# A change to a kernel

A Trainium2 kernel in raw Bass. Each change is traced through the code before it is run; then its result is given, and at the end why.

## The inputs

From the reference program:

~~~python
D_MODEL = 1024
BATCH = 1
SEQ = 128
DEPTH = 2
DEC_BATCH = 1
DEC_SEQ = 512
PAST_LEN = 128
GRID_W = 64
HEAD_DIM = 64
BRANCH_W = 256
N_BRANCH = 4
CHUNK = 128
GMLP_GROUPS = 4
CONV_W = 31
RWKV_HEADS = 4
N_DIR = 2
DECAY_LORA = 64
ICL_LORA = 64
GATE_LORA = 128
ATT_HEADS = 4
KV_HEADS = 2
Q_PER_KV = ATT_HEADS // KV_HEADS
WINDOW = 128
BLOCK = 128
ROPE_BASE = 10000.0
ATT_SCALE = HEAD_DIM ** -0.5
NEG_INF = -1e30
N_GROUPS = 4
EXPERTS_PER_GROUP = 4
N_EXPERTS = N_GROUPS * EXPERTS_PER_GROUP
TOP_K = 2
EXPERT_FF = 256
N_MOD = 6
RMS_EPS = 1e-6
LN_EPS = 1e-5
GN_EPS = 64e-5
SPLIT_SIZES = (BRANCH_W, BRANCH_W, BRANCH_W, BRANCH_W, BRANCH_W, BRANCH_W, BRANCH_W, N_DIR * DECAY_LORA, N_DIR * ICL_LORA, GATE_LORA, ATT_HEADS * HEAD_DIM, KV_HEADS * HEAD_DIM, KV_HEADS * HEAD_DIM)
IN_COLS = sum(SPLIT_SIZES)
kernel_name = 'hybrid_prefix_diffusion_step'
~~~

The reference program's inputs, by name, type and shape:

~~~text
x_prompt: float32 [1, 128, 1024]
x_sample: float32 [1, 512, 1024]
cache_k: float32 [1, 2, 128, 2, 64]
cache_v: float32 [1, 2, 128, 2, 64]
state_rwkv: float32 [1, 2, 2, 4, 64, 64]
c: float32 [1, 1024]
c_ctx: float32 [1024]
norm1_g: float32 [2, 1024]
norm2_g: float32 [2, 1024]
final_norm_g: float32 [1024]
w_mod: float32 [2, 1024, 6144]
b_mod: float32 [2, 6144]
w_in: float32 [2, 1024, 2688]
gmlp_ln_g: float32 [2, 256]
gmlp_ws: float32 [2, 4, 128, 128]
gmlp_bs: float32 [2, 4, 128]
conv_w: float32 [2, 31, 256]
conv_b: float32 [2, 256]
conv_ln_g: float32 [2, 256]
conv_ln_b: float32 [2, 256]
rwkv_w0: float32 [2, 2, 256]
rwkv_w2: float32 [2, 2, 64, 256]
rwkv_a0: float32 [2, 2, 256]
rwkv_a2: float32 [2, 2, 64, 256]
rwkv_g2: float32 [2, 128, 256]
rwkv_kk: float32 [2, 256]
rwkv_ka: float32 [2, 256]
rwkv_rk: float32 [2, 4, 64]
rwkv_lnx_g: float32 [2, 256]
rwkv_lnx_b: float32 [2, 256]
attn_sink: float32 [2, 4]
w_gate: float32 [2, 1024, 4096]
b_gate: float32 [2, 4096]
w_branch: float32 [2, 4, 256, 1024]
w_out: float32 [2, 1024, 1024]
w_rg: float32 [2, 1024, 4]
b_rg: float32 [2, 4]
w_re: float32 [2, 1024, 16]
b_re: float32 [2, 16]
w_e_gate: float32 [2, 16, 1024, 256]
w_e_up: float32 [2, 16, 1024, 256]
w_e_down: float32 [2, 16, 256, 1024]
~~~

## The kernel

This version passes the check below. Parts that the changes do not touch are left out, as marked.

~~~python
from contextlib import ExitStack
import numpy as np
# ... lines 3 to 8 stand in the diff
P = 128
D = 1024
DEPTH = 2
KT = D // P
NB = 5
LAT = NB - 1
TOK = NB * P
W = 256
FT = W // P
HD = 64
NE = 16
FF = 256
TAPS = 31
PAD = TAPS // 2
# ... lines 23 to 28 stand in the diff
SLOTS_MOD, SLOTS_IN, SLOTS_BEHIND, SLOTS_BACK, SLOTS_OUT, SLOTS_UP, SLOTS_DOWN = 4, 6, 16, KT, 2, NE, 8
AT_IN = SLOTS_MOD
AT_BEHIND = AT_IN + SLOTS_IN
# ... lines 32 to 39 stand in the diff
STAGES = 4
STEPS = [(0, 0), (1, 4), (2, 3), (3, 2), (4, 1)]
CONV_PARTS, STEP_PARTS = 22, 26
RMS_EPS, LN_EPS, GN_EPS = 1e-6, 1e-5, 64e-5
NEG = -1e30
SCALE = HD ** -0.5
def parts_behind():
    parts, turn = [], None
    for n in range(SLOTS_BEHIND // 2 * 9):
        bank = 6 + n % 2
        if n % 9 == 0:
            i = SLOTS_MOD + n // 9
            parts += [("rows", i, 0, bank), ("rows", i, 1, bank)]
            turn = ("cols", i, 0, bank)
            if len(parts) == CONV_PARTS - 1:
                parts.append(turn)
                turn = None
        else:
            i = n // 9 * 8 + n % 9 - 1
            parts += [("gate", i, 0, bank), ("gate", i, 1, bank)]
            if turn:
                parts.append(turn)
                turn = None
    return parts
PARTS = parts_behind()
assert len(PARTS) == CONV_PARTS + STEP_PARTS * 5
def closed(n):
    return n + (n < len(PARTS) and PARTS[n][2])
def counted(what, n):
    return sum(p[0] == what and (p[2] == 1 or what == "cols") for p in PARTS[:n])
def fields(sizes):
    at, out = 0, {}
    for name, n in sizes:
        out[name] = (at, n)
        at += n
    return out, at
COLS, NCOLS = fields([("norm1", KT), ("norm2", KT), ("bmod", 48), ("bgate", 32), ("gmlp_bs", 4), ("conv_w", FT * TAPS),
# ... lines 77 to 80 left out
FIX, NFIX = fields([("ident", P), ("cos", LAT * HD), ("sin", LAT * HD), ("band", 3 * P), ("iota", 4)])
SCANF, NSCANF = fields([("incl", 2 * P), ("excl", 2 * P), ("halves", 2)])
SCANB, NSCANB = fields([("gram", 4 * P), ("lev", (LEVELS - 1) * 2 * P), ("lev0", 4 * P)])
PER = {
# ... lines 85 to 89 left out
    **{name: 2 for name in ("ssq_done", "mod_scale_done", "mrow_mm", "mrow_done")},
    "xn_done": 2 * NB, "hT_mm": 2 * KT, "hT_act": KT, "hT_dve": KT,
# ... lines 92 to 97 left out
    "t_done": len(STEPS) * LEVELS,
    "var_ready": 5 + len(STEPS), "std_ready": 5 + len(STEPS),
    "slot_loaded": 16 * SLOTS // RING,
    **{name: MODS for name in ("mod_mm", "mod_rows", "modT_mm", "modc_done")},
# ... lines 102 to 112 stand in the diff
        self.layer, self.seen = 0, {}
    def value(self, name, k):
        return self.layer * PER[name] + k + (1 if name == "x_done" else 0)
    def next(self, name, n=1):
        self.seen[name] = self.seen.get(name, 0) + n
        return self.value(name, self.seen[name])
    def load(self, u):
        return self.layer * PER["slot_loaded"] + 16 * (u // RING + 1)
def build(nc, a):
    ctx = ExitStack()
    with ctx:
        def sb(name, cols, dt=F32):
            return ctx.enter_context(nc.sbuf_tensor(name, [P, cols], dt))
        def sem(name):
            return ctx.enter_context(nc.semaphore(name))
        slot_loaded = [sem(f"slot{u}_loaded") for u in range(RING)]
# ... lines 129 to 134 left out
        cb_done = sem("cb_done")
        cb_mm = sem("cb_mm")
# ... lines 137 to 145 left out
        down_mm = sem("down_mm")
        dve_chain = sem("dve_chain")
        egate_mm = sem("egate_mm")
# ... lines 149 to 161 left out
        glu_done = sem("glu_done")
        gmlp_mm = sem("gmlp_mm")
        gramB_mm = sem("gramB_mm")
        gramK_mm = sem("gramK_mm")
# ... lines 166 to 173 stand in the diff
        mix_done = sem("mix_done")
        modT_mm = sem("modT_mm")
        mod_mm = sem("mod_mm")
        mod_rows = sem("mod_rows")
        mod_scale_done = sem("mod_scale_done")
        modc_done = sem("modc_done")
        mrow_done = sem("mrow_done")
        mrow_mm = sem("mrow_mm")
# ... lines 182 to 198 left out
        router_mm = sem("router_mm")
# ... lines 200 to 206 left out
        silu_done = sem("silu_done")
# ... lines 208 to 222 left out
        up_mm = sem("up_mm")
# ... lines 224 to 228 left out
        wb0_loaded = sem("wb0_loaded")
        wb1_loaded = sem("wb1_loaded")
        wout_mm = sem("wout_mm")
        x_back = sem("x_back")
# ... lines 233 to 238 stand in the diff
        y_mm = sem("y_mm")
        y_stored = sem("y_stored")
        z_act = sem("z_act")
        z_dve = sem("z_dve")
# ... lines 243 to 250 stand in the diff
        fix = sb("fix", NFIX)
        scanf = sb("scan_sums", NSCANF)
        scanb = sb("scan_masks", NSCANB)
        mbc_t = sb("mod_rows", 2 * D)
        modc_t = sb("mod_cols", 96)
        sml = sb("small", 640)
        ps = ctx.enter_context(nc.psum_tensor("ps", [P, 4096], F32))
        x = Xt[:, :].rearrange("p (b d) -> p b d", b=NB)
        h = Ht[:, :].rearrange("p (k t) -> p k t", k=KT)
        def bank(b, n=512):
            return ps[:, b * 512:b * 512 + n]
# ... lines 262 to 264 left out
        def row(name):
            o, n = ROWS[name]
            return rows[:, o:o + n]
# ... lines 268 to 270 left out
        ident = fixed("ident")
        zab = arena[:, 0:NB * 1024].rearrange("p (b c) -> p b c", b=NB)
        zc = arena[:, 5120:5120 + NB * 768].rearrange("p (b c) -> p b c", b=NB)
        zl = arena[:, 8960:8960 + NB * 384].rearrange("p (b c) -> p b c", b=NB)
        lorT = arena[:, 8960:8960 + 3 * TOK].rearrange("p (g t) -> p g t", g=3)
        zd = arena[:, 10880:10880 + NB * 512].rearrange("p (b c) -> p b c", b=NB)
        brT = arena[:, 13440:13440 + 8 * TOK].rearrange("p (k t) -> p k t", k=8)
        stage = arena[:, 18560:18560 + STAGES * HALF].rearrange("p (i t) -> p i t", i=STAGES)
# ... lines 279 to 285 stand in the diff
        qT = Xt[:, 1920:1920 + 2 * TOK].rearrange("p (g t) -> p g t", g=2)
        kTz = Xt[:, 3200:3200 + 2 * (P + TOK)].rearrange("p (g t) -> p g t", g=2)
        sc = arena[:, 0:2048].rearrange("p (h s) -> p h s", h=4)
        pT = arena[:, 2048:4096].rearrange("p (s h q) -> p s h q", s=4, h=4)
        ropet = mbc_t[:, 0:LAT * 384].rearrange("p (b c) -> p b c", b=LAT)
# ... lines 291 to 293 left out
        Tm = arena[:, 0:1024].rearrange("p (g t) -> p g t", g=8)
        TT = arena[:, 1024:2048].rearrange("p (g t) -> p g t", g=8)
        Xm = arena[:, 2048:3072].rearrange("p (g t) -> p g t", g=8)
        ar = arena[:, 3072:5120].rearrange("p (g r e t) -> p g r e t", g=4, r=2, e=2)
        bT = arena[:, 10880:10880 + 512].rearrange("p (g t) -> p g t", g=4)
        kT = arena[:, 11392:11392 + 512].rearrange("p (g t) -> p g t", g=4)
        sw = arena[:, 11904:11904 + 512].rearrange("p (d c) -> p d c", d=2)
        aa = arena[:, 12416:12416 + 512].rearrange("p (d c) -> p d c", d=2)
        kks = arena[:, 12928:12928 + 512].rearrange("p (d c) -> p d c", d=2)
        rt = mbc_t[:, 0:512].rearrange("p (d c) -> p d c", d=2)
        at_ = mbc_t[:, 512:1024].rearrange("p (d c) -> p d c", d=2)
        bt = mbc_t[:, 1024:1536].rearrange("p (d c) -> p d c", d=2)
        kt_ = mbc_t[:, 1536:2048].rearrange("p (d c) -> p d c", d=2)
# ... lines 307 to 314 stand in the diff
        def small(n):
            off[0] += n
            assert off[0] <= 640
# ... lines 318 to 325 left out
        S = sb("scan_state", 256)[:, :].rearrange("p (g v) -> p g v", g=4)
# ... lines 327 to 332 left out
        gsel = small(20).rearrange("p (b e) -> p b e", b=NB)
        t16 = small(80).rearrange("p (b g e) -> p b g e", b=NB, g=4)
        ein = small(20).rearrange("p (b e) -> p b e", b=NB)
# ... lines 336 to 345 stand in the diff
        def slot(u):
            return ring[:, (u % RING) * SLOT:(u % RING + 1) * SLOT].rearrange("p (k c) -> p k c", k=KT)
        def over(ap, at, n):
            v = ap.unsqueeze(at)
            return v.broadcast_to([n if i == at else c for i, c in enumerate(v.shape)])
        block = ctx.enter_context(nc.Block())
        def z_copies(g, copy):
            j, b = g // NB, g % NB
            parts = {0: [(0, 512, zab, 0)], 1: [(0, 512, zab, 512)], 2: [(0, 512, zc, 0)],
# ... lines 355 to 360 left out
        def _(sp):
            now = Place()
            def load(u):
                if AT_BACK <= u < AT_OUT:
                    return sp.dma_start(ring[:, (u % RING) * SLOT:(u % RING) * SLOT + 4 * TOK], gates_dram[u - AT_BACK])
                at = u if u < AT_BACK else u - SLOTS_BACK
                src = a["stream"][bass.ds(now.layer * (SLOTS - SLOTS_BACK) + at, 1)].rearrange("o p c -> (o p) c")
                return sp.dma_start(ring[:, (u % RING) * SLOT:(u % RING + 1) * SLOT], src)
            for u in range(RING):
                load(u).then_inc(slot_loaded[u], 16)
            with sp.Fori(0, DEPTH) as layer:
                now.layer = layer
                u = RING
                for _ in range(SLOTS_MOD):
                    sp.wait_ge(mod_mm, now.next("mod_mm"))
                    load(u).then_inc(slot_loaded[u % RING], 16)
                    u += 1
                for _ in range(SLOTS_IN):
                    sp.wait_ge(z_mm, now.next("z_mm", 2 * NB))
                    load(u).then_inc(slot_loaded[u % RING], 16)
                    u += 1
                for f in range(KT):
                    sp.wait_ge(mod_mm, now.next("mod_mm"))
                    load(u).then_inc(slot_loaded[u % RING], 16)
                    u += 1
                    for i in range(8 * f, 8 * f + 8):
                        sp.wait_ge(sig_done, now.next("sig_done", 2))
                        at = i % 8 * HALF
                        sp.dma_start(gates_dram[f, :, at:at + HALF], stage[:, i % STAGES]).then_inc(gates_kept[i % STAGES], 16)
                    if u >= AT_BACK:
                        for i in range(STAGES):
                            sp.wait_ge(gates_kept[i], now.value("gates_kept", 16 * 2 * (u - AT_BACK + 1)))
                            sp.sem_inc(waits_settled, 1)
                    load(u).then_inc(slot_loaded[u % RING], 16)
                    u += 1
                for f in range(KT):
                    sp.wait_ge(mix_done, now.next("mix_done", 4))
                    sp.sem_inc(waits_settled, 1)
                    if u < AT_OUT:
                        for i in range(STAGES):
                            sp.wait_ge(gates_kept[i], now.value("gates_kept", 16 * 2 * (u - AT_BACK + 1)))
                            sp.sem_inc(waits_settled, 1)
                    load(u).then_inc(slot_loaded[u % RING], 16)
                    u += 1
                for _ in range(SLOTS_OUT):
# ... lines 406 to 417 stand in the diff
                sp.wait_ge(slot_loaded[u], 16 * (DEPTH * SLOTS // RING + 1))
        @block.gpsimd
        def _(pool):
# ... lines 421 to 426 left out
            with pool.Fori(0, DEPTH) as layer:
                now.layer = layer
                pool.wait_ge(x_done, now.value("x_done", 0))
                pick = bass.ds(layer, 1)
                pool.sem_inc(waits_settled, 1)
                pool.dma_start(cols[:, :], a["cols"][pick].rearrange("o p c -> (o p) c")).then_inc(params_loaded, 16)
                pool.dma_start(rows[:, :], a["rows"][pick].rearrange("o p c -> (o p) c").broadcast_to([P, NROWS])).then_inc(params_loaded, 16)
                pool.wait_ge(x_kept, now.next("x_kept", 16))
                pool.wait_ge(xn_done, now.value("xn_done", NB))
                pool.sem_inc(waits_settled, 1)
# ... lines 437 to 440 left out
                pool.sem_inc(waits_settled, 1)
# ... lines 442 to 444 left out
                pool.sem_inc(waits_settled, 1)
# ... lines 446 to 449 left out
                pool.sem_inc(waits_settled, 1)
# ... lines 451 to 454 left out
                pool.sem_inc(waits_settled, 1)
                nc.gpsimd.memset(ar[0:64, :, 1], 0.0)
                nc.gpsimd.memset(ar[64:128, :, 0], 0.0).then_inc(scan_ready, 1)
                for s, blocks in enumerate(STEPS):
# ... lines 459 to 468 left out
                    if s == 0:
                        pool.wait_ge(state_ready, now.next("state_ready"))
                        pool.sem_inc(waits_settled, 1)
# ... lines 472 to 474 left out
                pool.wait_ge(brT_done, now.next("brT_done"))
                pool.sem_inc(waits_settled, 1)
                wbranch = a["wbranch"][pick].rearrange("o p c -> (o p) c")
# ... lines 478 to 483 stand in the diff
            yv = arena[:, 0:NB * D].rearrange("p (b d) -> p b d", b=NB)
            pool.dma_start(a["y_prompt"], yv[:, 0]).then_inc(y_stored, 16)
            pool.dma_start(a["y_sample"].rearrange("(b p) d -> p b d", p=P), yv[:, 1:NB]).then_inc(y_stored, 16)
            pool.wait_ge(y_stored, 32)
        @block.tensor
        def _(pe):
            now = Place()
            def mm(out, lhsT, rhs, start=True, stop=True):
                return nc.tensor.matmul(out, lhsT, rhs, start=start, stop=stop)
            def transpose(out, in_):
                return nc.tensor.transpose(out, in_, ident)
            def h_transposes():
                pe.wait_ge(xn_done, now.next("xn_done", NB))
                for f in range(KT):
                    if f >= 4:
                        if f % 2 == 0:
                            pe.wait_ge(hT_act, now.next("hT_act"))
                        else:
                            pe.wait_ge(hT_dve, now.next("hT_dve"))
# ... lines 503 to 505 left out
                pe.wait_ge(hT_act, now.next("hT_act", 2))
                pe.wait_ge(hT_dve, now.next("hT_dve", 2))
# ... lines 508 to 512 left out
            def mod_row_products(j0):
                for g in range(2):
                    for f in range(KT):
                        ins = mm(ps[:, 2048 + g * D + f * P:2048 + g * D + (f + 1) * P],
                                 modc[:, j0 + f, g:g + 1].broadcast_to([P, P]), ident)
                ins.then_inc(mrow_mm, 1)
# ... lines 519 to 522 left out
            def mod_columns(i, bk):
                pe.wait_ge(mod_rows, now.value("mod_rows", i + 1))
# ... lines 525 to 527 left out
            def bank_left(what, i):
                if what == "rows":
                    pe.wait_ge(sig_done, now.value("sig_done", 2 * (8 * (i - SLOTS_MOD) - 1)))
                elif i % 8 == 1:
                    pe.wait_ge(modc_done, now.value("modc_done", SLOTS_MOD + i // 8 + 1))
                elif i >= 2:
                    pe.wait_ge(sig_done, now.value("sig_done", 2 * (i - 1)))
            def behind(lo, hi):
                for what, i, part, bk in PARTS[lo:hi]:
# ... lines 537 to 542 left out
                    if part == 0:
                        pe.wait_ge(slot_loaded[u % RING], now.load(u))
# ... lines 545 to 550 left out
                    else:
                        n, at = i % 8 // 2, i % 2 * HALF
# ... lines 553 to 556 left out
            with pe.Fori(0, DEPTH) as layer:
                now.layer = layer
                pe.wait_ge(x_done, now.value("x_done", 0))
                pe.wait_ge(slot_loaded[0], now.load(0))
                mod_rows_products(0, 0, 4, range(KT)).then_inc(mod_mm, 1)
                for i in range(1, SLOTS_MOD):
                    pe.wait_ge(slot_loaded[i % RING], now.load(i))
# ... lines 564 to 566 left out
                pe.wait_ge(modc_done, now.value("modc_done", SLOTS_MOD))
                h_transposes()
                for j in range(SLOTS_IN):
                    u = AT_IN + j
                    n = 512 if j < SLOTS_IN - 1 else P
                    pe.wait_ge(slot_loaded[(u) % RING], now.load(u))
# ... lines 573 to 599 left out
                for b in range(NB):
                    at = 0 if b == 0 else LAT_OUT + (b - 1) * P
# ... lines 602 to 605 left out
                pe.wait_ge(sig_done, now.value("sig_done", 2 * 8))
                pe.wait_ge(modc_done, now.value("modc_done", SLOTS_MOD + 2))
# ... lines 608 to 616 left out
                for b in range(NB):
                    lo, hi = (0, 0) if b == 0 else (max(1, b - 1), min(LAT, b + 1))
# ... lines 619 to 649 left out
                for s, blocks in enumerate(STEPS):
# ... lines 651 to 674 left out
                    for half, src, made in ((0, bT, gramB_mm), (2048, kT, gramK_mm)):
                        if made is gramK_mm:
                            pe.wait_ge(sig_done, now.value("sig_done", 2 * counted("gate", closed(part + 12))))
                            pe.wait_ge(mod_rows, now.value("mod_rows", SLOTS_MOD + counted("rows", closed(part + 12))))
                            pe.wait_ge(modc_done, now.value("modc_done", SLOTS_MOD + counted("cols", closed(part + 12))))
# ... lines 680 to 683 left out
                        ins.then_inc(made, 1)
# ... lines 685 to 737 left out
                pe.wait_ge(sig_done, now.value("sig_done", 2 * PIECES))
                pe.wait_ge(modc_done, now.value("modc_done", MODS))
# ... lines 740 to 743 left out
                for f in range(KT):
                    if f == 1:
                        pe.wait_ge(wb1_loaded, now.next("wb1_loaded", 16))
                    for n in range(4):
                        unit = 4 * f + n
                        if unit == 2:
                            pe.wait_ge(mrow_done, now.next("mrow_done"))
# ... lines 751 to 758 left out
                for c in range(SLOTS_OUT):
                    pe.wait_ge(slot_loaded[(AT_OUT + c) % RING], now.load(AT_OUT + c))
                    for b in range(NB):
                        g = c * NB + b
                        if g >= 8:
                            pe.wait_ge(xo_done, now.next("xo_done"))
                        for k in range(KT):
                            ins = mm(bank(g % 8), mixT[:, k, b * P:(b + 1) * P], slot(AT_OUT + c)[:, k, :], k == 0, k == KT - 1)
                        ins.then_inc(wout_mm, 1)
                pe.wait_ge(xo_done, now.next("xo_done", 8))
                h_transposes()
                router = col("router").rearrange("p (k e) -> p k e", k=KT)
                for b in range(NB):
# ... lines 772 to 816 stand in the diff
            A = nc.scalar.activation
            def squares():
                for b in range(NB):
                    ins = A(xn[:, b, :], x[:, b, :], ACT.Square, accum_out=ssq[:, b:b + 1])
                ins.then_inc(ssq_done, 1)
            def root(ap):
                act.wait_ge(var_ready, now.next("var_ready"))
                A(ap, ap, ACT.Sqrt).then_inc(std_ready, 1)
            def h_scaled(b_at):
                for f in range(0, KT, 2):
# ... lines 827 to 831 left out
                    A(h[:, f, P:TOK], ps[:, o + P:o + TOK], ACT.Identity, bias=modc[:, b_at + f, 1:2],
                                     scale=A1[:, f, 1:2]).then_inc(hT_act, 1)
# ... lines 834 to 839 left out
            def mod_row_out(i, bk):
                act.wait_ge(mod_mm, now.value("mod_mm", i + 1))
                nc.scalar.copy(mod_row, bank(bk)[0:2, :]).then_inc(mod_rows, 1)
            def mod_column_out(i, bk):
                act.wait_ge(modT_mm, now.value("modT_mm", i + 1))
# ... lines 845 to 847 left out
            def behind_out(lo, hi):
                for what, i, part, bk in PARTS[lo:hi]:
# ... lines 850 to 853 left out
                    elif what == "gate" and part:
                        f, n = i // 8, i % 8 // 2
                        act.wait_ge(gate_mm, now.value("gate_mm", 2 * (i + 1)))
                        if i >= STAGES:
                            act.wait_ge(gates_kept[i % STAGES], now.value("gates_kept", 16 * (i // STAGES)))
# ... lines 859 to 861 left out
            A(cS, cS, ACT.Silu).then_inc(silu_c_done, 1)
            with act.Fori(0, DEPTH) as layer:
                now.layer = layer
                act.wait_ge(x_done, now.value("x_done", 0))
# ... lines 866 to 873 left out
                for g in range(0, 30, 2):
                    act.wait_ge(z_mm, now.next("z_mm", 2))
                    z_copies(g, nc.scalar.copy).then_inc(z_act, 1)
# ... lines 877 to 879 left out
                A(zab[:, :, 0:512], zab[:, :, 0:512], ACT.Gelu_apprx_tanh).then_inc(gelu_done, 1)
                A(zab[:, :, 768:1024], zab[:, :, 768:1024], ACT.Sigmoid).then_inc(bsig_done, 1)
                A(zl[:, :, 256:384], zl[:, :, 256:384], ACT.Sigmoid)
                A(zl[:, :, 0:128], zl[:, :, 0:128], ACT.Tanh).then_inc(lora_done, 1)
# ... lines 884 to 894 left out
                A(zab[:, :, 512:768], zab[:, :, 512:768], ACT.Silu).then_inc(oB_done, 1)
# ... lines 896 to 901 left out
                nc.scalar.copy(kTz[64:128, 1, P:P + TOK], ps[64:128, 2048:2048 + TOK]).then_inc(qT_done, 1)
                for b in range(NB):
# ... lines 904 to 907 left out
                    A(snk, snk, ACT.Exp).then_inc(probs_done, 1)
# ... lines 909 to 913 left out
                for s, blocks in enumerate(STEPS):
# ... lines 915 to 917 left out
                    A(aa, aa, ACT.Sigmoid).then_inc(wa_done, 1)
# ... lines 919 to 923 left out
                    A(gm.rearrange("p g e -> p (g e)"), bank(4, 8), ACT.Exp).then_inc(exp_done, 1)
# ... lines 925 to 930 left out
                    nc.scalar.copy(bT, bank(2).rearrange("p (g t) -> p g t", g=4)).then_inc(tildeT_act, 1)
                    behind_out(part + 10, part + 14)
                    for lev in range(LEVELS - 1):
                        act.wait_ge(x_mm, now.next("x_mm"))
                        nc.scalar.copy(Xm.rearrange("p g t -> p (g t)"), ps[:, 0:1024]).then_inc(xm_done, 1)
                        behind_out(part + 14 + 2 * lev, part + 16 + 2 * lev)
                    act.wait_ge(u_mm, now.next("u_mm"))
                    nc.scalar.copy(ub.rearrange("p g v -> p (g v)"), bank(2)).then_inc(u_done, 1)
# ... lines 939 to 942 left out
                act.wait_ge(mrow_mm, now.next("mrow_mm"))
                nc.scalar.copy(mrow[:, 0, :], ps[:, 2048:3072])
                nc.scalar.copy(mrow[:, 1, :], ps[:, 3072:4096]).then_inc(mrow_done, 1)
                act.wait_ge(xo_done, now.next("xo_done", 10))
# ... lines 947 to 972 stand in the diff
            ins.then_inc(final_sums, 1)
            act.wait_ge(final_var, 1)
            A(rstd, rstd, ACT.Sqrt).then_inc(final_std, 1)
        @block.vector
        def _(dve):
# ... lines 978 to 989 left out
            def h_scaled(b_at):
                for f in range(1, KT, 2):
# ... lines 992 to 994 left out
                    V.tensor_scalar(h[:, f, P:TOK], ps[:, o + P:o + TOK], A1[:, f, 1:2],
                                                   modc[:, b_at + f, 1:2], ALU.mult, ALU.add).then_inc(hT_dve, 1)
# ... lines 997 to 1000 left out
            def layer_stats(src):
# ... lines 1002 to 1005 left out
                dve.sem_inc(waits_settled, 1)
# ... lines 1007 to 1033 left out
            V.memset(stats, 0.0).then_inc(x_done, 1)
            with dve.Fori(0, DEPTH) as layer:
# ... lines 1036 to 1038 left out
                dve.wait_ge(modc_done, now.next("modc_done", SLOTS_MOD))
# ... lines 1040 to 1098 left out
                for b in range(NB):
                    lo, hi = (0, 0) if b == 0 else (max(1, b - 1), min(LAT, b + 1))
# ... lines 1101 to 1132 left out
                for s, blocks in enumerate(STEPS):
# ... lines 1134 to 1206 left out
                    V.tensor_tensor(Tm, Tm, over(ident, 1, 8), ALU.add).then_inc(t_done, 1)
                    for lev in range(LEVELS - 1):
# ... lines 1209 to 1212 left out
                        V.tensor_tensor(TT, TT, ps[:, 2048:3072].rearrange("p (g t) -> p g t", g=8), ALU.subtract).then_inc(t_done, 1)
# ... lines 1214 to 1248 left out
                V.tensor_tensor(y20, y20, over(gst, 2, HD), ALU.subtract).then_inc(dve_chain, 1)
# ... lines 1250 to 1274 left out
                for unit in range(4 * KT):
                    f, n = unit // 4, unit % 4
                    u = AT_BACK + f
                    if n == 0:
                        dve.wait_ge(slot_loaded[u % RING], now.load(u))
# ... lines 1280 to 1282 left out
                    if n == 0:
                        V.tensor_tensor(mixT[:, f, :], gate, ps[:, o:o + TOK], ALU.mult).then_inc(mix_done, 1)
                    else:
                        V.tensor_tensor(gate, gate, ps[:, o:o + TOK], ALU.mult).then_inc(dve_chain, 1)
# ... lines 1287 to 1289 left out
                dve.wait_ge(mrow_done, now.next("mrow_done"))
                dve.wait_ge(x_back, now.next("x_back", 16))
                def add_to_x(g):
                    c, b = g // NB, g % NB
                    acc, xv = bank(g % 8), x[:, b, c * 512:(c + 1) * 512]
                    V.tensor_tensor(acc, acc, mrow[:, 0 if b == 0 else 1, c * 512:(c + 1) * 512], ALU.mult).then_inc(dve_chain, 1)
                    dve.wait_ge(dve_chain, now.next("dve_chain"))
                    return V.tensor_tensor(xv, xv, acc, ALU.add)
                for g in range(10):
                    dve.wait_ge(wout_mm, now.next("wout_mm"))
                    add_to_x(g).then_inc(xo_done, 1)
                dve.wait_ge(xo_done, now.next("xo_done", 10))
                x_scaled()
                dve.wait_ge(modc_done, now.next("modc_done", MODS - SLOTS_MOD))
                mod_scale(4 * KT, "norm2")
                h_scaled(3 * KT)
                dve.wait_ge(router_mm, now.next("router_mm"))
# ... lines 1307 to 1323 left out
                V.tensor_tensor(ein[:, :, 0], m2_, m1, ALU.subtract).then_inc(route_max, 1)
# ... lines 1325 to 1339 left out
                V.memset(comb, 0.0).then_inc(dve_chain, 1)
                dve.wait_ge(dve_chain, now.next("dve_chain"))
                for b in range(NB):
# ... lines 1343 to 1365 stand in the diff
            dve.wait_ge(final_std, 1)
            V.reciprocal(rstd, rstd).then_inc(final_chain, 1)
            dve.wait_ge(final_chain, 1)
            dve.wait_ge(final_g_loaded, 16)
            for b in range(NB):
                ins = V.scalar_tensor_tensor(xn[:, b, :], x[:, b, :], rstd[:, b:b + 1], arena[:, 10240:10240 + D],
                                             ALU.mult, ALU.mult)
            ins.then_inc(final_done, 1)
def shape_constants():
    t = np.arange(P)
    fix = np.zeros((P, NFIX), np.float32)
    o = FIX["ident"][0]
    fix[:, o:o + P] = np.eye(P)
    half = HD // 4
# ... lines 1380 to 1394 left out
    s_, t_ = t[:, None], t[None, :]
    rate = -np.exp(-0.5)
    for d in range(2):
        lead = (s_ < 64) if d == 0 else (s_ >= 64)
        up, before = (s_ <= t_, s_ < t_) if d == 0 else (s_ >= t_, s_ > t_)
# ... lines 1400 to 1421 left out
def kernel(**inputs):
    import concourse.bacc as bacc
    from concourse.bass_utils import run_bass_kernel_spmd
    i = {k: np.asarray(v) for k, v in inputs.items()}
    L = DEPTH
    def tiles(w, n=512):
        v = w.reshape(L, -1, P, w.shape[-1] // n, n)
        return v.transpose(0, 3, 2, 1, 4).reshape(L, v.shape[3], P, -1)
    q0 = 2176
    order = np.concatenate([np.arange(q0), *[q0 + hd * HD + np.arange(HD) for hd in (0, 2, 1, 3)], np.arange(q0 + W, 2688)])
# ... lines 1432 to 1442 stand in the diff
        return v.reshape(L, -1, P).transpose(0, 2, 1)
    def diagonal(w):
        z = np.zeros((L, 2, 64, 2, W), np.float32)
        for d in range(2):
            z[:, d, :, d] = w[:, d]
        return z.reshape(L, P, 2 * W)
    cols = {
        "norm1": vec(i["norm1_g"]), "norm2": vec(i["norm2_g"]), "bmod": vec(i["b_mod"]), "bgate": vec(i["b_gate"]),
        "gmlp_bs": i["gmlp_bs"].transpose(0, 2, 1),
        "conv_w": i["conv_w"].reshape(L, TAPS, FT, P).transpose(0, 3, 2, 1).reshape(L, P, -1),
        "conv_b": vec(i["conv_b"]), "wsT": i["gmlp_ws"].transpose(0, 3, 1, 2).reshape(L, P, 4 * P),
# ... lines 1454 to 1458 left out
    rows = {
# ... lines 1460 to 1487 left out
~~~

## The check

Each version is built for the chip and then run in the instruction-level simulator with its race detector on. The run must end, and the outputs must be finite and agree with the reference within bounds. A version can fail by a data race, a semaphore race, a deadlock, NaN or inf, wrong values, a read of memory that it has not written, or a refusal by the build. The simulator fills memory that was never written with NaN and refuses most reads of bytes that still belong to an earlier tile.

## Change 1, to the kernel above

~~~diff
--- before.py
+++ after.py
@@ -3,6 +3,7 @@
 import concourse.bass as bass
 from concourse import mybir
 F32 = mybir.dt.float32
+F32R = mybir.dt.float32r
 ALU = mybir.AluOpType
 ACT = mybir.ActivationFunctionType
 AX = mybir.AxisListType
@@ -23,6 +24,7 @@
 LINE = PAD + P + PAD + LAT * P + PAD
 OUTS = LINE - 2 * PAD
 LAT_OUT = P + PAD
+EG = NE // 4
 LEVELS = 7
 SLOT = KT * 512
 MODS = 12
@@ -32,8 +34,8 @@
 AT_BACK = AT_BEHIND + SLOTS_BEHIND
 AT_OUT = AT_BACK + SLOTS_BACK
 AT_UP = AT_OUT + SLOTS_OUT
-AT_DOWN = AT_UP + SLOTS_UP
-SLOTS = AT_DOWN + SLOTS_DOWN
+SLOTS = AT_UP + SLOTS_UP + SLOTS_DOWN
+HALVES = 2 * (SLOTS_UP + SLOTS_DOWN)
 RING = 2
 HALF = TOK // 2
 PIECES = KT * 4 * 2
@@ -102,11 +104,13 @@
     "gate_mm": 2 * PIECES, "sig_done": 2 * PIECES, "gates_kept": 16 * PIECES // STAGES,
     "z_mm": 2 * SLOTS_IN * NB, "z_act": SLOTS_IN * NB // 2, "z_dve": SLOTS_IN * NB // 2,
     "proj_mm": KT * 4, "mix_done": KT * 4,
-    "wout_mm": SLOTS_OUT * NB, "xo_done": SLOTS_OUT * NB, "down_mm": SLOTS_DOWN, "x_done": 2 * NB,
+    "wout_mm": SLOTS_OUT * NB, "xo_done": SLOTS_OUT * NB, "down_mm": SLOTS_DOWN * NB, "xe_done": 6 * NB,
+    "hhi_done": 1, "hlo_done": 1, **{name: HALVES for name in ("hi_done", "lo_done", "half_used")},
+    "x_done": 2 * NB,
     **{name: NE for name in ("cb_mm", "cb_done")},
     **{name: NE * 4 for name in ("egate_mm", "up_mm", "silu_done", "hid_done")},
     "params_loaded": 2 * 16, "x_kept": 16, "cache_out": 2 * 16, "state_stored": 16, "x_back": 16, "wb0_loaded": 16, "wb1_loaded": 16,
-    "dve_chain": 291,
+    "dve_chain": 291 + 2 * 4 * NE + 3 * 2 * NB,
 }
 class Place:
     def __init__(self):
@@ -166,8 +170,13 @@
         hT_act = sem("hT_act")
         hT_dve = sem("hT_dve")
         hT_mm = sem("hT_mm")
+        half_used = sem("half_used")
+        hhi_done = sem("hhi_done")
+        hi_done = sem("hi_done")
         hid_done = sem("hid_done")
+        hlo_done = sem("hlo_done")
         keys_ready = sem("keys_ready")
+        lo_done = sem("lo_done")
         lorT_done = sem("lorT_done")
         lorT_mm = sem("lorT_mm")
         lora_done = sem("lora_done")
@@ -233,6 +242,7 @@
         x_done = sem("x_done")
         x_kept = sem("x_kept")
         x_mm = sem("x_mm")
+        xe_done = sem("xe_done")
         xm_done = sem("xm_done")
         xn_done = sem("xn_done")
         xo_done = sem("xo_done")
@@ -243,8 +253,11 @@
         z_mm = sem("z_mm")
         waits_settled = sem("waits_settled")
         Xt = sb("x", NB * D)
+        h_at = nc.sbuf_base
         Ht = sb("h", KT * TOK)
+        ring_at = nc.sbuf_base
         ring = sb("ring", RING * SLOT)
+        arena_at = nc.sbuf_base
         arena = sb("arena", 20480)
         cols = sb("cols", NCOLS)
         rows = sb("rows", NROWS)
@@ -279,7 +292,14 @@
         xn = arena[:, 0:NB * D].rearrange("p (b d) -> p b d", b=NB)
         wb = arena[:, 0:8192].rearrange("p (f n k c) -> p f n k c", f=KT, n=4, k=2)
         mixT = arena[:, 8192:8192 + KT * TOK].rearrange("p (k t) -> p k t", k=KT)
-        hid = arena[:, :].rearrange("p (k t) -> p k t", k=32)
+        def split(name, at, n):
+            return nc.alloc_sbuf_tensor_at(name, [P, n], F32R, offset=at)
+        w_hi = split("w_hi", arena_at, SLOT)[:, :]
+        w_lo = split("w_lo", ring_at, RING * SLOT)[:, :]
+        h_hi = split("h_hi", arena_at + 4 * 5120, KT * TOK)[:, :].rearrange("p (k t) -> p k t", k=KT)
+        h_lo = split("h_lo", h_at, KT * TOK)[:, :].rearrange("p (k t) -> p k t", k=KT)
+        hid_hi = split("hid_hi", arena_at + 4 * 10240, KT * TOK)[:, :].rearrange("p (k t) -> p k t", k=KT)
+        hid_lo = split("hid_lo", arena_at + 4 * 15360, KT * TOK)[:, :].rearrange("p (k t) -> p k t", k=KT)
         cin = [Xt[:, f * LINE:(f + 1) * LINE] for f in range(FT)]
         cacc = [Xt[:, 1400 + f * OUTS:1400 + (f + 1) * OUTS] for f in range(FT)]
         qkr = Xt[:, 0:NB * 384].rearrange("p (b c) -> p b c", b=NB)
@@ -307,8 +327,8 @@
         ub = nl[:, 0:4, :].rearrange("p a t -> p (a t)").rearrange("p (g v) -> p g v", g=8)
         sa = nl[:, 4:8, :].rearrange("p a t -> p (a t)").rearrange("p (g v) -> p g v", g=8)
         y = brT[:, 4:6, :].rearrange("p k t -> p (k t)").rearrange("p (b c) -> p b c", b=NB)
-        sil = mbc_t[:, 0:640].rearrange("p (i t) -> p i t", i=2)
-        cbs = mbc_t[:, 640:640 + 1280].rearrange("p (i t) -> p i t", i=2)
+        sil = rows[:, 0:640].rearrange("p (i t) -> p i t", i=2)
+        cbs = rows[:, 640:640 + 1280].rearrange("p (i t) -> p i t", i=2)
         mrow = mbc_t[:, :].rearrange("p (g d) -> p g d", g=2)
         modc = modc_t[:, :].rearrange("p (j g) -> p j g", g=2)
         off = [0]
@@ -336,10 +356,15 @@
         oh1 = small(20).rearrange("p (b e) -> p b e", b=NB)
         oh2 = small(20).rearrange("p (b e) -> p b e", b=NB)
         m1, m2_, gw, ix = small(NB), small(NB), small(NB), small(NB)
-        comb = arena[:, 5120:5120 + NB * P].rearrange("p (b e) -> p b e", b=NB)
+        comb = arena[:, 4096:4096 + NB * P].rearrange("p (b e) -> p b e", b=NB)
         combT_t = sb("combT", TOK)
         combT = combT_t[:, :]
         state_out = sb("scan_state_out", 256)[:, :].rearrange("p (g v) -> p g v", g=4)
+        def half_of(ap, v):
+            at = (AT_UP + v // 2) % RING * SLOT + v % 2 * (SLOT // 2)
+            return ap[:, at:at + SLOT // 2]
+        def hi_of(v):
+            return w_hi[:, v % 2 * (SLOT // 2):(v % 2 + 1) * (SLOT // 2)]
         mod_row = combT_t[0:2, 0:512]
         gates_dram = nc.dram_tensor("gates", [KT, P, 4 * TOK], F32, kind="Internal").ap()
         x_kept_dram = nc.dram_tensor("x_kept", [P, NB * D], F32, kind="Internal").ap()
@@ -406,12 +431,8 @@
                     sp.wait_ge(wout_mm, now.next("wout_mm", NB))
                     load(u).then_inc(slot_loaded[u % RING], 16)
                     u += 1
-                for _ in range(SLOTS_UP):
-                    sp.wait_ge(up_mm, now.next("up_mm", 4))
-                    load(u).then_inc(slot_loaded[u % RING], 16)
-                    u += 1
-                for _ in range(SLOTS_DOWN):
-                    sp.wait_ge(down_mm, now.next("down_mm"))
+                for _ in range(SLOTS_UP + SLOTS_DOWN):
+                    sp.wait_ge(half_used, now.next("half_used", 2))
                     load(u).then_inc(slot_loaded[u % RING], 16)
                     u += 1
             for u in range(RING):
@@ -478,6 +499,9 @@
                 pool.dma_start(arena[:, 0:1024], wbranch[:, 0:1024]).then_inc(wb0_loaded, 16)
                 pool.dma_start(arena[:, 1024:8192], wbranch[:, 1024:8192]).then_inc(wb1_loaded, 16)
                 pool.dma_start(Xt[:, :], x_kept_dram).then_inc(x_back, 16)
+                pool.wait_ge(router_mm, now.next("router_mm"))
+                pool.wait_ge(hhi_done, now.next("hhi_done"))
+                nc.gpsimd.tensor_tensor(h_lo, h, h_hi.bitcast(F32), ALU.subtract).then_inc(hlo_done, 1)
             pool.wait_ge(x_done, 1 + DEPTH * PER["x_done"])
             pool.dma_start(arena[:, 10240:10240 + D], a["final_g"].broadcast_to([P, D])).then_inc(final_g_loaded, 16)
             pool.wait_ge(final_done, 1)
@@ -772,45 +796,66 @@
                     for k in range(KT):
                         ins = mm(ps[:, b * 20:(b + 1) * 20], h[:, k, b * P:(b + 1) * P], router[:, k, :], k == 0, k == KT - 1)
                 ins.then_inc(router_mm, 1)
+                mod_row_products(5 * KT)
                 pe.wait_ge(comb_done, now.next("comb_done"))
                 for b in range(NB):
                     ins = transpose(ps[:, 1024 + b * P:1024 + (b + 1) * P], comb[:, b, :])
                 ins.then_inc(combT_mm, 1)
                 pe.wait_ge(combT_done, now.next("combT_done"))
-                for e in range(NE):
-                    if e:
+                pe.wait_ge(mrow_done, now.next("mrow_done"))
+                pe.wait_ge(hlo_done, now.next("hlo_done"))
+                v = 0
+                for g in range(4):
+                    for e in range(g * EG, (g + 1) * EG):
+                        if e:
+                            pe.wait_ge(cb_done, now.next("cb_done"))
+                        for lo, hi in ((0, 512), (512, TOK)):
+                            ins = mm(ps[:, 3072 + lo:3072 + hi], ident[:, e:e + 1].broadcast_to([P, P]), combT[:, lo:hi])
+                        ins.then_inc(cb_mm, 1)
+                        for f in range(2):
+                            pe.wait_ge(lo_done, now.next("lo_done"))
+                            parts = [t.rearrange("p (k i c) -> p k i c", k=KT, i=2) for t in (hi_of(v), half_of(w_lo, v))]
+                            for hf in range(2):
+                                unit = 4 * e + 2 * f + hf
+                                if unit >= 3 and unit % (4 * EG) >= 3:
+                                    pe.wait_ge(hid_done, now.value("hid_done", unit - 2))
+                                at = slice(hf * HALF, (hf + 1) * HALF)
+                                for i, made in enumerate((egate_mm, up_mm)):
+                                    for k in range(KT):
+                                        out = bank(2 * (unit % 3) + i, HALF)
+                                        mm(out, parts[0][:, k, i, :], h_hi[:, k, at], k == 0, False)
+                                        mm(out, parts[0][:, k, i, :], h_lo[:, k, at], False, False)
+                                        ins = mm(out, parts[1][:, k, i, :], h_hi[:, k, at], False, k == KT - 1)
+                                    ins.then_inc(made, 1)
+                            pe.sem_inc(half_used, 1)
+                            v += 1
+                    pe.wait_ge(hid_done, now.value("hid_done", 4 * EG * (g + 1)))
+                    if g == 3:
                         pe.wait_ge(cb_done, now.next("cb_done"))
-                    for lo, hi in ((0, 512), (512, TOK)):
-                        ins = mm(ps[:, 3072 + lo:3072 + hi], ident[:, e:e + 1].broadcast_to([P, P]), combT[:, lo:hi])
-                    ins.then_inc(cb_mm, 1)
-                    pe.wait_ge(slot_loaded[(AT_UP + e) % RING], now.load(AT_UP + e))
-                    w = slot(AT_UP + e)
-                    for f in range(2):
-                        for hf in range(2):
-                            unit = 4 * e + 2 * f + hf
-                            if unit >= 3:
-                                pe.wait_ge(hid_done, now.next("hid_done"))
-                            for i, made in enumerate((egate_mm, up_mm)):
-                                for k in range(KT):
-                                    ins = mm(bank(2 * (unit % 3) + i, 320), w[:, k, i * FF + f * P:i * FF + (f + 1) * P],
-                                             h[:, k, hf * 320:(hf + 1) * 320], k == 0, k == KT - 1)
-                                ins.then_inc(made, 1)
-                pe.wait_ge(hid_done, now.next("hid_done", 3))
-                pe.wait_ge(cb_done, now.next("cb_done"))
-                mod_row_products(5 * KT)
-                pe.wait_ge(mrow_done, now.next("mrow_done"))
-                for c in range(2):
-                    if c:
-                        pe.wait_ge(x_done, now.next("x_done", 2))
-                    for s4 in range(4):
-                        u = AT_DOWN + 4 * c + s4
-                        pe.wait_ge(slot_loaded[(u) % RING], now.load(u))
-                        for k in range(KT):
-                            kt = s4 * KT + k
+                    else:
+                        pe.wait_ge(cb_done, now.value("cb_done", EG * (g + 1)))
+                    for c in range(2):
+                        for half in range(2):
+                            pe.wait_ge(lo_done, now.next("lo_done"))
+                            parts = [t.rearrange("p (k c) -> p k c", k=4) for t in (hi_of(v), half_of(w_lo, v))]
                             for b in range(NB):
-                                ins = mm(bank((c * NB + b) % 8), hid[:, kt, b * P:(b + 1) * P], slot(u)[:, k, :],
-                                         kt == 0, kt == 31)
-                        ins.then_inc(down_mm, 1)
+                                if c and not half and b >= 3:
+                                    if g < 3:
+                                        pe.wait_ge(xe_done, now.value("xe_done", 10 * g + b - 2))
+                                    else:
+                                        pe.wait_ge(x_done, now.value("x_done", b - 2))
+                                out = bank((c * NB + b) % 8)
+                                for k in range(4):
+                                    kt, bs = 4 * half + k, slice(b * P, (b + 1) * P)
+                                    mm(out, hid_hi[:, kt, bs], parts[0][:, k, :], kt == 0, False)
+                                    mm(out, hid_hi[:, kt, bs], parts[1][:, k, :], False, False)
+                                    ins = mm(out, hid_lo[:, kt, bs], parts[0][:, k, :], False, kt == 7)
+                                if half:
+                                    ins.then_inc(down_mm, 1)
+                            pe.sem_inc(half_used, 1)
+                            v += 1
+                    if g < 3:
+                        pe.wait_ge(xe_done, now.value("xe_done", 10 * (g + 1)))
         @block.scalar
         def _(act):
             now = Place()
@@ -947,26 +992,43 @@
                 squares()
                 root(rstd)
                 h_scaled(3 * KT)
+                act.wait_ge(hT_act, now.next("hT_act", KT))
+                act.wait_ge(hT_dve, now.next("hT_dve", KT))
+                nc.scalar.copy(h_hi, h).then_inc(hhi_done, 1)
+                act.wait_ge(mrow_mm, now.next("mrow_mm"))
+                nc.scalar.copy(mrow[:, 0, :], ps[:, 2048:3072])
+                nc.scalar.copy(mrow[:, 1, :], ps[:, 3072:4096]).then_inc(mrow_done, 1)
                 act.wait_ge(route_max, now.next("route_max"))
                 A(lg[:, :, 0:4], lg[:, :, 0:4], ACT.Exp)
                 A(ein[:, :, 0:1], ein[:, :, 0:1], ACT.Exp).then_inc(route_exp, 1)
                 act.wait_ge(combT_mm, now.next("combT_mm"))
                 nc.scalar.copy(combT, ps[:, 1024:1024 + TOK]).then_inc(combT_done, 1)
-                for e in range(NE):
-                    act.wait_ge(cb_mm, now.next("cb_mm"))
-                    if e >= 2:
-                        act.wait_ge(hid_done, now.value("hid_done", 4 * (e - 1)))
-                    nc.scalar.copy(cbs[:, e % 2, :], ps[:, 3072:3072 + TOK]).then_inc(cb_done, 1)
-                    for i in range(4):
-                        unit = 4 * e + i
+                def round_weights(v):
+                    u = AT_UP + v // 2
+                    if v % 2 == 0:
+                        act.wait_ge(slot_loaded[u % RING], now.load(u))
+                    if v >= 2:
+                        act.wait_ge(half_used, now.value("half_used", v - 1))
+                    nc.scalar.copy(hi_of(v), half_of(ring, v)).then_inc(hi_done, 1)
+                round_weights(0)
+                for v in range(HALVES):
+                    if v + 1 < HALVES:
+                        round_weights(v + 1)
+                    g, at = v // (2 * EG + 4), v % (2 * EG + 4)
+                    if at >= 2 * EG:
+                        continue
+                    e, f = g * EG + at // 2, at % 2
+                    if f == 0:
+                        act.wait_ge(cb_mm, now.next("cb_mm"))
+                        if e >= 2:
+                            act.wait_ge(hid_done, now.value("hid_done", 4 * (e - 1)))
+                        nc.scalar.copy(cbs[:, e % 2, :], ps[:, 3072:3072 + TOK]).then_inc(cb_done, 1)
+                    for hf in range(2):
+                        unit = 4 * e + 2 * f + hf
                         act.wait_ge(egate_mm, now.next("egate_mm"))
                         if unit >= 2:
                             act.wait_ge(hid_done, now.value("hid_done", unit - 1))
-                        A(sil[:, unit % 2, :], bank(2 * (unit % 3), 320), ACT.Silu).then_inc(silu_done, 1)
-                act.wait_ge(mrow_mm, now.next("mrow_mm"))
-                act.wait_ge(hid_done, now.value("hid_done", 4 * NE))
-                nc.scalar.copy(mrow[:, 0, :], ps[:, 2048:3072])
-                nc.scalar.copy(mrow[:, 1, :], ps[:, 3072:4096]).then_inc(mrow_done, 1)
+                        A(sil[:, unit % 2, :], bank(2 * (unit % 3), HALF), ACT.Silu).then_inc(silu_done, 1)
             act.wait_ge(x_done, 1 + DEPTH * PER["x_done"])
             for b in range(NB):
                 ins = A(xn[:, b, :], x[:, b, :], ACT.Square, accum_out=ssq[:, b:b + 1])
@@ -1343,23 +1405,44 @@
                     ins = V.tensor_tensor(comb[:, b, 0:16].rearrange("p (g e) -> p g e", g=4), over(gsel[:, b], 2, 4),
                                           over(oh1[:, b], 1, 4), ALU.mult)
                 ins.then_inc(comb_done, 1)
-                for unit in range(4 * NE):
-                    e, i = unit // 4, unit % 4
-                    f, hf = i // 2, i % 2
-                    s_ = sil[:, unit % 2, :]
-                    dve.wait_ge(silu_done, now.next("silu_done"))
-                    dve.wait_ge(up_mm, now.next("up_mm"))
-                    V.tensor_tensor(s_, s_, bank(2 * (unit % 3) + 1, 320), ALU.mult).then_inc(dve_chain, 1)
-                    dve.wait_ge(dve_chain, now.next("dve_chain"))
-                    if i == 0:
-                        dve.wait_ge(cb_done, now.next("cb_done"))
-                    V.tensor_tensor(hid[:, 2 * e + f, hf * 320:(hf + 1) * 320], s_,
-                                                     cbs[:, e % 2, hf * 320:(hf + 1) * 320], ALU.mult).then_inc(hid_done, 1)
-                dve.wait_ge(mrow_done, now.next("mrow_done"))
-                for g in range(10):
-                    if g % NB == 0:
-                        dve.wait_ge(down_mm, now.next("down_mm", 4))
-                    add_to_x(g).then_inc(x_done, 1)
+                def weights_rest(v):
+                    dve.wait_ge(hi_done, now.next("hi_done"))
+                    V.tensor_tensor(half_of(w_lo, v), half_of(ring, v), hi_of(v).bitcast(F32), ALU.subtract).then_inc(lo_done, 1)
+                weights_rest(0)
+                for v in range(HALVES):
+                    if v + 1 < HALVES:
+                        weights_rest(v + 1)
+                    g, at = v // (2 * EG + 4), v % (2 * EG + 4)
+                    if at < 2 * EG:
+                        e, f = g * EG + at // 2, at % 2
+                        for hf in range(2):
+                            unit = 4 * e + 2 * f + hf
+                            s_ = sil[:, unit % 2, :]
+                            tokens = slice(hf * HALF, (hf + 1) * HALF)
+                            place = [t[:, 2 * (e % EG) + f, tokens] for t in (hid_hi, hid_lo)]
+                            dve.wait_ge(silu_done, now.next("silu_done"))
+                            dve.wait_ge(up_mm, now.next("up_mm"))
+                            V.tensor_tensor(s_, s_, bank(2 * (unit % 3) + 1, HALF), ALU.mult).then_inc(dve_chain, 1)
+                            dve.wait_ge(dve_chain, now.next("dve_chain"))
+                            if f == 0 and hf == 0:
+                                dve.wait_ge(cb_done, now.next("cb_done"))
+                            V.tensor_tensor(s_, s_, cbs[:, e % 2, tokens], ALU.mult).then_inc(dve_chain, 1)
+                            dve.wait_ge(dve_chain, now.next("dve_chain"))
+                            V.tensor_copy(place[0], s_).then_inc(dve_chain, 1)
+                            dve.wait_ge(dve_chain, now.next("dve_chain"))
+                            V.tensor_tensor(place[1], s_, place[0].bitcast(F32), ALU.subtract).then_inc(hid_done, 1)
+                    elif at % 2:
+                        c = (at - 2 * EG) // 2
+                        if v == 2 * EG + 1:
+                            dve.wait_ge(mrow_done, now.next("mrow_done"))
+                        if g and c == 0:
+                            dve.wait_ge(xe_done, now.value("xe_done", 10 * g))
+                        for b in range(NB):
+                            dve.wait_ge(down_mm, now.next("down_mm"))
+                            if g < 3:
+                                add_to_x(c * NB + b).then_inc(xe_done, 1)
+                            else:
+                                add_to_x(c * NB + b).then_inc(x_done, 1)
                 dve.wait_ge(x_done, now.next("x_done", 10))
             dve.wait_ge(final_sums, 1)
             V.tensor_scalar(rstd, ssq, 1.0 / D, RMS_EPS, ALU.mult, ALU.add).then_inc(final_var, 1)
@@ -1432,11 +1515,13 @@
     w_in = np.zeros((L, D, 3072), np.float32)
     w_in[:, :, :2688] = i["w_in"][:, :, order]
     gate = i["w_gate"].reshape(L, KT, P, 4, KT, P).transpose(0, 4, 2, 1, 3, 5).reshape(L, KT, P, SLOT)
-    up = np.stack([i["w_e_gate"], i["w_e_up"]], 3).reshape(L, NE, KT, P, 2 * FF).transpose(0, 1, 3, 2, 4).reshape(L, NE, P, SLOT)
-    down = i["w_e_down"].reshape(L, 4, KT, P, 2, 512).transpose(0, 4, 1, 3, 2, 5).reshape(L, SLOTS_DOWN, P, SLOT)
+    up = np.stack([i["w_e_gate"], i["w_e_up"]], 3).reshape(L, NE, KT, P, 2, 2, P).transpose(0, 1, 3, 5, 2, 4, 6)
+    up = up.reshape(L, 4, EG, P, SLOT)
+    down = i["w_e_down"].reshape(L, 4, KT, P, 2, 512).transpose(0, 1, 4, 3, 2, 5).reshape(L, 4, 2, P, SLOT)
+    experts = np.concatenate([up, down], 2).reshape(L, SLOTS_UP + SLOTS_DOWN, P, SLOT)
     mod = tiles(i["w_mod"])
     behind = np.stack([mod[:, SLOTS_MOD:], gate], 2).reshape(L, SLOTS_BEHIND, P, SLOT)
-    stream = np.concatenate([mod[:, :SLOTS_MOD], tiles(w_in), behind, tiles(i["w_out"]), up, down], 1).reshape(-1, P, SLOT)
+    stream = np.concatenate([mod[:, :SLOTS_MOD], tiles(w_in), behind, tiles(i["w_out"]), experts], 1).reshape(-1, P, SLOT)
     stream = np.concatenate([stream, np.zeros((RING, P, SLOT), np.float32)])
     wbranch = i["w_branch"].reshape(L, 4, 2, P, KT, P).transpose(0, 3, 4, 1, 2, 5).reshape(L, P, 8 * D)
     def vec(v):
~~~

### Trace

1. Hunks in order.
- `F32R`, `EG = 4`. `AT_DOWN` goes; `SLOTS` keeps its sum; `HALVES = 48`.
- `PER`: `down_mm` 40, `xe_done` 30, `hi_done`/`lo_done`/`half_used` 48, `dve_chain` +158.
- Five semaphores for the split, plus `xe_done`.
- F32R views at fixed addresses: `w_hi` (arena 0..4095), `w_lo` on `ring`, `h_hi` (arena 5120..10239), `h_lo` on `Ht`, `hid_hi` (10240..15359), `hid_lo` (15360..20479).
- `sil`/`cbs` move from `mbc_t` to `rows`; `comb` moves to arena 4096..4735.
- sp: the last 24 loads wait on `half_used`.
- pool: subtracts `h_hi` from `h` into `h_lo`.
- tensor: earlier `mod_row_products(5 * KT)`, three products per term, down projection per group of four experts.
- scalar: `h_hi`, early `mrow`, `round_weights`.
- vector: `weights_rest`, hid split, 40 adds.
- host: weights reordered.

2. Counts. Units stay 64. Each now makes three `dve_chain` increments instead of one: +128 = `2 * 4 * NE`. Adds go from 10 to 40: +30 = `3 * 2 * NB`. `down_mm` is 4 groups × 2 × 5 = 40. `xe_done` is 3 × 10 = 30. Halves per group are 8 + 4 = 12, so 48. sp takes `half_used` in 24 steps of 2, also 48. `hT_act` and `hT_dve` are KT per layer, four per `h_scaled` call, so the wait for KT covers both calls if no left-out scalar line advances that counter. The counts agree.

3. Host order. The up slot becomes P, f, k, i, c; half f holds 8·2·128 = 2048 words, as `"p (k i c)"` reads it. The down slot is group, c, P, k, 512; each half holds four k. `hid` index `2 * (e % EG) + f` matches `kt` 0..7 within a group. The layouts agree.

4. Arena lifetimes. Do `w_hi` and `comb` overwrite live `xn`? Vector takes `router_mm` before routing, and router products follow `h_transposes`, so the `xn` reads are finished. `combT_mm` precedes `round_weights(0)` through `combT_done`'s copy on scalar. `mixT` reaches 13311, but `wout_mm` and `xo_done` precede the new `h`, so `h_hi` and `hid_hi` reuse it safely. `final_g` loads at 10240 only after all `x_done`. This closes.

5. `h_lo` over `h`. Pool waits `router_mm` and `hhi_done`; scalar's copy waits both `hT` counts. PE uses `h_lo` after `hlo_done`. Pool touches SBUF only. Both input and output use the same element positions. This closes on `pe.wait_ge(hlo_done, now.next("hlo_done"))`.

6. `mrow` and PSUM before the experts. `mod_row_products(5 * KT)` writes banks 4 to 7; router logits are in bank 0 and comb transposes in banks 2 and 3. Scalar copies banks 4 to 7 and raises `mrow_done`. PE waits for it before `cb` in banks 6 and 7. The first `mrow` was consumed before `h` was made. `mrow_mm` and `mrow_done` are taken twice per layer. This closes.

7. Banks of the experts. Unit 3 reuses banks 0 and 1 and waits `hid_done` 1; unit 17 in group 1 uses banks 4 and 5, unused since the previous group's final `hid_done` and `xe_done` waits. Unit 63 waits 61, thus unit 60 is finished. Down c=0 uses banks 0 to 4. c=1 uses 5, 6, 7, 0, 1; b=3 waits `10 * g + 1`, b=4 `10 * g + 2`, so the adds from banks 0 and 1 are done. `cb_done` covers banks 6 and 7. Accumulation groups stay in separate banks, with `start` only at `kt == 0`. Group 3 uses `x_done`, whose `value` adds the initial one. This closes.

8. Can the engines block? At v=0 scalar rounds halves 0 and 1 without `half_used`. At v=7 it rounds 8 after `half_used` 7, namely halves 0 to 6. PE at half 7 needs older units, which vector finishes in earlier trips. At v=9 vector calls `weights_rest(10)`, whose rounding needs `half_used` 9, half 8 done; PE is then at half 9 with its `lo_done` given. Half 10, b=3, needs adds made at v=9, after `weights_rest(10)`. At v=11 rounding 12 needs `half_used` 11, half 10 done, and the new slot is loaded after `half_used` 10. At v=47 nothing is rounded ahead. No cycle appears.

9. `rows` reuse. `sil` and `cbs` span 1920 columns; the routing that could read parameter rows precedes `comb_done`. `cbs` for e waits `hid_done` of 4(e−1); `sil` for unit waits unit−1, so two slots back is consumed. The next `rows` DMA waits for the previous layer's `x_done`. `NROWS` is left out, so the extent is not formed here.

10. Who releases weight bytes? Scalar writes `hi_of(v)` over half v−2 after `act.wait_ge(half_used, now.value("half_used", v - 1))`. sp overwrites a ring slot, which holds `w_lo`, after two more `half_used`. The only source is `pe.sem_inc(half_used, 1)`, a separate instruction after the matmuls. Is it a completion signal?
In the up halves the last matmul carries `ins.then_inc(made, 1)`, i.e. `up_mm`; neither scalar's rounding nor sp waits on that. In down half 0 the matmuls carry no increment at all.

11. The Trainium skill's PSUM page separates engine instructions from sequencer-only semaphore operations: the sequencer waits only for prior instructions to be dispatched, so an increment on a trailing nop may fire while a matmul is in flight. It demands the increment on the producing matmul or on a drain. There is no drain or wait between the last matmul and `pe.sem_inc`.

12. Does another wait supply the missing order? For v=2, scalar needs half 0 finished. In trip v=1 it calls `round_weights(2)` before taking half 1's `egate_mm`. It has taken half 0's `egate_mm` for units 0 and 1. The final up group of unit 1 (24 matmuls reading `hi_of(0)` and `half_of(w_lo, 0)`) follows that `egate_mm`. `hid_done` 0, for unit 1, does not cover it. So only `half_used` 1 guards it: the copy into `hi_of(2)` may meet those reads.
The ring: after `half_used` 2, sp loads the third expert slot into slot 0 of the pair while the last up matmuls of half 1 may still read `w_lo`. No `up_mm` wait remains there; the removed line was `sp.wait_ge(up_mm, now.next("up_mm", 4))`, which did sit on the matmul.
At v=10 the copy over `hi_of(8)` rests on `half_used` 9 after down half 0, which has no completion increment. The same gap recurs.

13. The existing `sem_inc(waits_settled, 1)` lines are no precedent: no printed line waits on that semaphore.

14. Operands: F32R outputs come from engine writes, each matmul pair is F32R with F32R, and `h_hi`, `hi_of(v)` and `place[0]` are read back through `bitcast(F32)`. The SBUF base reads are taken immediately before each allocation. How the builder treats those calls is not decided by the printed lines.

15. Ranking: values, counts, banks and progress hold. The one unordered thing is the release of weight bytes by a sequencer increment, first met when scalar rounds half 2 and when sp reloads the first expert slot. A race between PE reads and those SBUF writes is forecast; it would pass only if the detector treats that increment as in order with matmul completion.

Verdict before the run: it fails with a data race (chance of passing: 35 in 100).

### Result

The version failed with a data race.

~~~text
RaceCondition: Single-core race (core 0)
WRITE(w_hi_49) without proper synchronization with prior op READ(w_hi_49) which is PE instruction #2852, but this WRITE is only synchronized with PE instructions through #2850.
Prior Instruction I-4981 :  PE Matmult out=[dt.float32@ps_set+1536:[[4096, 128], [1, 320]]] in=[dt.float32r@h_lo_52_set+320:[[5120, 128], [1, 320]], dt.float32r@w_hi_49_set+128:[[4096, 128], [1, 128]]] start_tensor_calc=False stop_tensor_calc=False tile_size=(128, 128) tile_position=(0, 0) 
Current Instruction I-10447 : ACT TensorCopy wait:S[half_used]>=R[Activation_tmp_10444] out=[dt.float32r@w_hi_49_set:[[4096, 128], [1, 2048]]] in=[dt.float32@ring_set+4096:[[8192, 128], [1, 2048]]]  update:S[hi_done]++1
~~~

## Trying a fix

Steps 10 to 12 found this. READ #2852 is the `h_lo` product at k=0 in unit 1's up group; the ACT copy into `hi_of(2)` is covered only through #2850, likely that unit's last gate product. Matmuls must carry `half_used`, in both down halves too.

~~~diff
--- before.py
+++ after.py
@@ -105,9 +105,10 @@
     "z_mm": 2 * SLOTS_IN * NB, "z_act": SLOTS_IN * NB // 2, "z_dve": SLOTS_IN * NB // 2,
     "proj_mm": KT * 4, "mix_done": KT * 4,
-    "wout_mm": SLOTS_OUT * NB, "xo_done": SLOTS_OUT * NB, "down_mm": SLOTS_DOWN * NB, "xe_done": 6 * NB,
+    "wout_mm": SLOTS_OUT * NB, "xo_done": SLOTS_OUT * NB, "down_mm": SLOTS_DOWN * (NB - 1), "xe_done": 6 * NB,
     "hhi_done": 1, "hlo_done": 1, **{name: HALVES for name in ("hi_done", "lo_done", "half_used")},
     "x_done": 2 * NB,
     **{name: NE for name in ("cb_mm", "cb_done")},
-    **{name: NE * 4 for name in ("egate_mm", "up_mm", "silu_done", "hid_done")},
+    "up_mm": NE * 2,
+    **{name: NE * 4 for name in ("egate_mm", "silu_done", "hid_done")},
     "params_loaded": 2 * 16, "x_kept": 16, "cache_out": 2 * 16, "state_stored": 16, "x_back": 16, "wb0_loaded": 16, "wb1_loaded": 16,
     "dve_chain": 291 + 2 * 4 * NE + 3 * 2 * NB,
@@ -827,6 +828,5 @@
                                         mm(out, parts[0][:, k, i, :], h_lo[:, k, at], False, False)
                                         ins = mm(out, parts[1][:, k, i, :], h_hi[:, k, at], False, k == KT - 1)
-                                    ins.then_inc(made, 1)
-                            pe.sem_inc(half_used, 1)
+                                    ins.then_inc(half_used if hf and i else made, 1)
                             v += 1
                     pe.wait_ge(hid_done, now.value("hid_done", 4 * EG * (g + 1)))
@@ -851,7 +851,8 @@
                                     mm(out, hid_hi[:, kt, bs], parts[1][:, k, :], False, False)
                                     ins = mm(out, hid_lo[:, kt, bs], parts[0][:, k, :], False, kt == 7)
-                                if half:
+                                if b == NB - 1:
+                                    ins.then_inc(half_used, 1)
+                                elif half:
                                     ins.then_inc(down_mm, 1)
-                            pe.sem_inc(half_used, 1)
                             v += 1
                     if g < 3:
@@ -1422,5 +1423,8 @@
                             place = [t[:, 2 * (e % EG) + f, tokens] for t in (hid_hi, hid_lo)]
                             dve.wait_ge(silu_done, now.next("silu_done"))
-                            dve.wait_ge(up_mm, now.next("up_mm"))
+                            if hf:
+                                dve.wait_ge(half_used, now.value("half_used", v + 1))
+                            else:
+                                dve.wait_ge(up_mm, now.next("up_mm"))
                             V.tensor_tensor(s_, s_, bank(2 * (unit % 3) + 1, HALF), ALU.mult).then_inc(dve_chain, 1)
                             dve.wait_ge(dve_chain, now.next("dve_chain"))
@@ -1439,5 +1443,8 @@
                             dve.wait_ge(xe_done, now.value("xe_done", 10 * g))
                         for b in range(NB):
-                            dve.wait_ge(down_mm, now.next("down_mm"))
+                            if b == NB - 1:
+                                dve.wait_ge(half_used, now.value("half_used", v + 1))
+                            else:
+                                dve.wait_ge(down_mm, now.next("down_mm"))
                             if g < 3:
                                 add_to_x(c * NB + b).then_inc(xe_done, 1)
~~~

Each half's last matmul now raises `half_used`, so the scalar and sp waits cover all its reads. The vector engine takes that count where `up_mm` or `down_mm` gave way. Totals per layer are 48 for `half_used`, 32 for `up_mm` and 32 for `down_mm`. Bank reuse and progress are unchanged. What remains is a fault the early stop hid, in later groups, the second layer or the F32R values. Chance of passing: 77 in 100.

The patched version passed the check.

The run confirms that attaching `half_used` to each half's last matmul cures the race; the patched version was not run on a chip. Vector's new waits name the same matmuls as before, so no part of the change is given up. "Matmuls must carry `half_used`" is too strong: a drain, or another count carried by those matmuls, would also do. No run tested the down-half hunks alone, so the need for them rests on the rule and not on a run.

## Why change 1 failed

The Trainium skill's PSUM page decides it: the sequencer waits for dispatch only, so an increment by a separate instruction can fire while a matmul is in flight. It belongs on the producing matmul or on a drain. Before the change, sp waited on `up_mm` and `down_mm`, both attached to matmuls, and no scalar copy wrote over weights.

A chip could give wrong results too: weights could be overwritten under a running matmul (not run).

The trace in hindsight. Steps 10 to 12 decided it: the increment is a separate sequencer instruction, and scalar's copy for half 2 rests on it alone. The result settles the doubt at the end of step 15: the checker does not order the increment after matmul completion. The ring reload in step 12 and the down half in steps 10 and 12 were not reported; the patched version puts both behind increments carried by matmuls. Step 2 rested on left-out scalar lines for `hT_act`, step 9 on the unprinted `NROWS`, and step 14 on builder behaviour; the patch touches none of those lines, and the patched version passed with them.

To carry over. When an engine hands a buffer back by a semaphore, check that the increment is carried by the last engine instruction that reads the buffer, by a later one that completes after it, or by a drain, and not by a bare `sem_inc` that follows.
